# A change to a kernel

A Trainium2 kernel in raw Bass for eight cores. Each change is traced through the code before it is run; then its result is given, and at the end why.

## The inputs

From the reference program:

~~~python
D_MODEL = 1024
BATCH = 16
SEQ = 256
DEPTH = 2
DEC_BATCH = 4
DEC_SEQ = 2048
PAST_LEN = 512
GRID_W = 64
N_HEADS = 8
N_KV_HEADS = 2
HEAD_DIM = 64
GQA_GROUP = N_HEADS // N_KV_HEADS
ATTN_WIDTH = N_HEADS * HEAD_DIM
KV_WIDTH = N_KV_HEADS * HEAD_DIM
WINDOW = 128
BLOCK = 128
ROPE_BASE = 10000.0
CONV_WIDTH = 512
CHUNK = 128
GMLP_WIDTH = 1024
GMLP_GROUPS = 8
GMLP_GROUP_DIM = GMLP_WIDTH // GMLP_GROUPS
D_FF = 2816
EPS = 1e-6
NEG_INF = -1e30
N_EVEN = (DEPTH + 1) // 2
N_ODD = DEPTH // 2
N_ATTN_LAYERS = N_EVEN
EVEN_IN_WIDTH = ATTN_WIDTH + 2 * KV_WIDTH + 3 * CONV_WIDTH
kernel_name = 'hybrid_prefix_diffusion_step'
def setup_inputs(seed: int = 0) -> dict:
    key = jax.random.key(seed)
    ks = jax.random.split(key, 24)
    def nrm(k, shape, scale):
        return jax.random.normal(k, shape, jnp.float32) * scale
    D = D_MODEL
    return {
        'x_prompt': nrm(ks[0], (BATCH, SEQ, D), 1.0),
        'x_sample': nrm(ks[1], (DEC_BATCH, DEC_SEQ, D), 1.0),
        'cache_k': nrm(ks[2], (DEC_BATCH, N_ATTN_LAYERS, PAST_LEN, N_KV_HEADS, HEAD_DIM), 1.0),
        'cache_v': nrm(ks[3], (DEC_BATCH, N_ATTN_LAYERS, PAST_LEN, N_KV_HEADS, HEAD_DIM), 1.0),
        'c': nrm(ks[4], (DEC_BATCH, D), 1.0),
        'c_ctx': nrm(ks[5], (D,), 1.0),
        'ada_w': nrm(ks[6], (DEPTH, D, 6 * D), 0.5 * D ** -0.5),
        'ada_b': nrm(ks[7], (DEPTH, 6 * D), 0.02),
        'norm_mix_g': 1.0 + nrm(ks[8], (DEPTH, D), 0.05),
        'norm_ffn_g': 1.0 + nrm(ks[9], (DEPTH, D), 0.05),
        'w_in_even': nrm(ks[10], (N_EVEN, D, EVEN_IN_WIDTH), D ** -0.5),
        'q_norm_g': 1.0 + nrm(ks[11], (N_EVEN, HEAD_DIM), 0.05),
        'k_norm_g': 1.0 + nrm(ks[12], (N_EVEN, HEAD_DIM), 0.05),
        'sink_logit': nrm(ks[13], (N_EVEN, N_HEADS), 0.5),
        'short_conv_w': nrm(ks[14], (N_EVEN, 3, CONV_WIDTH), 3 ** -0.5),
        'w_out_even': nrm(ks[15], (N_EVEN, ATTN_WIDTH + CONV_WIDTH, D), (ATTN_WIDTH + CONV_WIDTH) ** -0.5),
        'w_in_odd': nrm(ks[16], (N_ODD, D, 2 * GMLP_WIDTH), D ** -0.5),
        'gmlp_norm_g': 1.0 + nrm(ks[17], (N_ODD, GMLP_WIDTH), 0.05),
        'w_spatial': nrm(ks[18], (N_ODD, GMLP_GROUPS, CHUNK, CHUNK), 0.5 * CHUNK ** -0.5),
        'b_spatial': 1.0 + nrm(ks[19], (N_ODD, GMLP_GROUPS, CHUNK), 0.1),
        'w_out_odd': nrm(ks[20], (N_ODD, GMLP_WIDTH, D), GMLP_WIDTH ** -0.5),
        'w_up': nrm(ks[21], (DEPTH, D, 2 * D_FF), D ** -0.5),
        'ffn_conv_w': nrm(ks[22], (DEPTH, 3, 2 * D_FF), 3 ** -0.5),
        'w_down': nrm(ks[23], (DEPTH, D_FF, D), D_FF ** -0.5),
    }
~~~

## The kernel

This version passes the check below. Parts that the changes do not touch are left out, as marked.

~~~python
import math
from collections import deque
from contextlib import ExitStack
import numpy as np
import concourse.bass as bass
import concourse.mybir as mybir
from concourse.bass_utils import run_bass_kernel_spmd
F32 = mybir.dt.float32
BF16 = mybir.dt.bfloat16
U8 = mybir.dt.uint8
AF = mybir.ActivationFunctionType
ALU = mybir.AluOpType
ENGINES = ("pe", "act", "dve", "pool", "sp")
class Acc:
    __slots__ = ("ap", "parts")
    def __init__(self, ap, parts):
        self.ap = ap
        self.parts = parts
    def sub(self, ap):
        return Acc(ap, self.parts)
class T:
    def __init__(self, handle, name, shape, lo=None, hi=None, psum=False):
        self.h = handle
        self.name = name
        self.shape = tuple(shape)
        self.psum = psum
        self.lo = lo
        self.hi = hi
        self.alias = []
        self.ents = []
        self.seen = {}
        self.last = -1
# ... lines 33 to 52 left out
    def whole(self):
        return self[tuple(slice(None) for _ in self.shape)]
def dram(ap):
    return Acc(ap, [])
def _overlap(b1, b2):
    for (l1, h1), (l2, h2) in zip(b1, b2):
        if h1 <= l2 or h2 <= l1:
            return False
    return True
def _covers(b1, b2):
    for (l1, h1), (l2, h2) in zip(b1, b2):
        if l1 > l2 or h1 < h2:
            return False
    return True
class Op:
    __slots__ = ("idx", "eng", "emit", "deps", "is_dma", "sig", "sem", "semval", "waits")
    def __init__(self, idx, eng, emit, is_dma):
        self.idx = idx
        self.eng = eng
        self.emit = emit
        self.deps = set()
        self.is_dma = is_dma
        self.sig = False
        self.sem = None
        self.semval = None
        self.waits = None
class Prog:
    def __init__(self, nc):
        self.nc = nc
        self.ops = []
        self.final_dmas = []
        self.tiles = []
    def place(self, name, shape, dt, base, off, limit):
        size = 4 if dt is F32 else 2
        for s in shape[1:]:
            size *= s
        assert off % 32 == 0 and off + size <= limit, (name, off, size, limit)
        t = T(self.nc.alloc_sbuf_tensor_at(name, list(shape), dt, offset=base + off), name, shape, off, off + size)
        for o in self.tiles:
            if o.lo < t.hi and t.lo < o.hi:
                o.alias.append(t)
                t.alias.append(o)
        self.tiles.append(t)
        return t
    def _inherit(self, t):
        for o in t.alias:
# ... lines 99 to 113 left out
            t.seen[o.name] = o.last
    def add(self, eng, emit, reads=(), writes=(), is_dma=False, after=()):
        op = Op(len(self.ops), eng, emit, is_dma)
        self.ops.append(op)
# ... lines 118 to 125 left out
        for (t, _) in rd + wr:
# ... lines 127 to 146 left out
        for (t, _) in rd + wr:
            t.last = op.idx
        op.deps.discard(op.idx)
        return op
    def mm(self, out, lhsT, rhs, start=True, stop=True, **kw):
        return self.add("pe", lambda e: e.matmul(out.ap, lhsT.ap, rhs.ap, start=start, stop=stop, **kw),
                        reads=[lhsT, rhs], writes=[out])
    def transpose(self, out, in_, ident):
        return self.add("pe", lambda e: e.transpose(out.ap, in_.ap, ident.ap),
                        reads=[in_, ident], writes=[out])
    def act(self, out, in_, func, bias=None, scale=None, accum_out=None):
        reads = [in_]
        kw = {}
        if bias is not None:
            if isinstance(bias, Acc):
                reads.append(bias)
                kw["bias"] = bias.ap
            else:
                kw["bias"] = bias
        if scale is not None:
            if isinstance(scale, Acc):
                reads.append(scale)
                kw["scale"] = scale.ap
            else:
                kw["scale"] = scale
        writes = [out]
        if accum_out is not None:
            writes.append(accum_out)
            kw["accum_out"] = accum_out.ap
        return self.add("act", lambda e: e.activation(out.ap, in_.ap, func, **kw), reads=reads, writes=writes)
    def tt(self, eng, out, in0, in1, op):
        return self.add(eng, lambda e: e.tensor_tensor(out.ap, in0.ap, in1.ap, op), reads=[in0, in1], writes=[out])
    def ts(self, eng, out, in0, s1, s2, op0, op1=None):
        reads = [in0]
        a1, a2 = s1, s2
        if isinstance(s1, Acc):
            reads.append(s1)
            a1 = s1.ap
        if isinstance(s2, Acc):
            reads.append(s2)
            a2 = s2.ap
        if op1 is None:
            return self.add(eng, lambda e: e.tensor_scalar(out.ap, in0.ap, a1, a2, op0), reads=reads, writes=[out])
        return self.add(eng, lambda e: e.tensor_scalar(out.ap, in0.ap, a1, a2, op0, op1), reads=reads, writes=[out])
    def stt(self, eng, out, in0, scalar, in1, op0, op1):
        reads = [in0, in1]
        sc = scalar
        if isinstance(scalar, Acc):
            reads.append(scalar)
            sc = scalar.ap
        return self.add(eng, lambda e: e.scalar_tensor_tensor(out.ap, in0.ap, sc, in1.ap, op0, op1),
                        reads=reads, writes=[out])
    def copy(self, eng, out, in_):
        if eng == "act":
            return self.add(eng, lambda e: e.copy(out.ap, in_.ap), reads=[in_], writes=[out])
        return self.add(eng, lambda e: e.tensor_copy(out.ap, in_.ap), reads=[in_], writes=[out])
    def recip(self, out, in_):
        return self.add("dve", lambda e: e.reciprocal(out.ap, in_.ap), reads=[in_], writes=[out])
    def memset(self, eng, out, val):
        return self.add(eng, lambda e: e.memset(out.ap, val), writes=[out])
    def dma(self, q, out, in_, final=False, after=()):
        op = self.add(q, lambda e: e.dma_start(out.ap, in_.ap), reads=[in_], writes=[out], is_dma=True, after=after)
        if final:
            self.final_dmas.append(op)
        return op
    def lower(self, sems):
# ... lines 213 to 218 left out
        for op in ops:
            need_c = {}
            need_d = []
            for d in op.deps:
                p = ops[d]
                if p.is_dma:
                    if d not in waited_dma[op.eng]:
                        need_d.append(d)
                else:
# ... lines 228 to 291 left out
        def _(e):
            prog.emit_engine("sp", e)
        @block.tensor
        def _(e):
            prog.emit_engine("pe", e)
        @block.scalar
        def _(e):
            prog.emit_engine("act", e)
        @block.vector
        def _(e):
            prog.emit_engine("dve", e)
        @block.gpsimd
        def _(e):
            prog.emit_engine("pool", e)
D = 1024
KC = 8
EPS = 1e-6
DFF = 2816
NFC = 22
NS_IN = 1281
NPR = 256
XW = 1672
C_SA = 1
C_SB = 771
C_P = 1158
PST = 257
USABLE = 212800
class Tok:
    def __init__(self, name, c0, n, cond, pair=False, hc0=None):
        self.name = name
        self.c0 = c0
        self.n = n
        self.cond = cond
        self.pair = pair
        self.hc0 = c0 if hc0 is None else hc0
def cols(t, k, tok, base=None):
    c0 = tok.c0 if base is None else base
    if tok.pair:
        acc = t[:, k, c0:c0 + PST + NPR]
        v = t.h[:, k, c0:c0 + 2 * PST].rearrange("p (a c) -> p a c", a=2)[:, :, 0:NPR]
        return acc.sub(v)
    return t[:, k, c0:c0 + tok.n]
def flat(t, tok):
    acc = t[:, 0:tok.n]
    if tok.pair:
        return acc.sub(t.h[:, 0:2 * NPR].rearrange("p (a c) -> p a c", a=2))
    return acc
def slab_cols(s):
    j0 = 4 * s
    j1 = min(j0 + 4, NFC)
    return j0, j1
def build():
    nc = bass.Bass("TRN2", target_bir_lowering=False)
    def din(name, shape):
        return nc.dram_tensor(name, list(shape), F32, kind="ExternalInput")
    def dout(name, shape):
        return nc.dram_tensor(name, list(shape), F32, kind="ExternalOutput")
    d_x0 = din("x_sa0", [128, KC, 384])
    d_x1 = din("x_sa1", [128, KC, 384])
    d_x2 = din("x_sb", [128, KC, 385])
# ... lines 352 to 357 left out
    d_qkv = din("w_qkv", [128, KC * 768])
# ... lines 359 to 369 left out
    d_cst = din("consts", [128, 2, 128])
# ... lines 371 to 375 left out
    P = Prog(nc)
    es = ExitStack()
    with es:
        arena = es.enter_context(nc.sbuf_tensor("arena", [128, USABLE], U8))
        base = 16512
        sems = {}
        for e in ("pe", "act", "dve", "pool"):
            sems[e] = es.enter_context(nc.semaphore("s_" + e))
        for e, n in (("sp", 16), ("pool", 12)):
            sems["dma_" + e] = [es.enter_context(nc.semaphore(f"d_{e}{i}")) for i in range(n)]
        ps_all = es.enter_context(nc.psum_tensor("ps_b", [128, 8, 512], F32))
# ... lines 387 to 389 left out
        held = set()
        def bank(hold=False):
            ids = pool_banks[0]
            while True:
                i = ids[bank_rr[0] % len(ids)]
                bank_rr[0] += 1
                if i not in held:
                    break
            if hold:
                held.add(i)
            return banks[i]
        def release(b):
            held.discard(banks.index(b))
        def use_banks(ids):
            pool_banks[0] = list(ids)
        cur = [0]
        def al(name, shape, dt=F32):
            size = 4 if dt is F32 else 2
            for s_ in shape[1:]:
                size *= s_
            t = P.place(name, shape, dt, base, cur[0], USABLE)
            cur[0] += -(-size // 32) * 32
            return t
        xT = al("xT", [128, KC, XW])
        hT = al("hT", [128, KC, XW], BF16)
# ... lines 415 to 417 left out
        rmat_bf = al("rmat_bf", [128, 128], BF16)
# ... lines 419 to 421 left out
        gmod = al("gmod", [128, 2, 2, KC, 2])
# ... lines 423 to 426 left out
        SL = cur[0]
        PB = SL + 49152
# ... lines 429 to 443 left out
            def __getitem__(self, idx):
                return self.t[:, self.off:self.off + self.n].sub(self.ap[idx])
# ... lines 446 to 451 left out
        SMALL_N = o_
        def sl(name, shape, off, dt=BF16):
            return P.place(name, shape, dt, base, SL + off, PB)
        def pb(name, shape, off, dt=F32):
            return P.place(name, shape, dt, base, PB + off, USABLE)
        w_qkv = sl("w_qkv", [128, KC, 768], 0)
# ... lines 458 to 460 left out
        h_sx = sl("h_sx", [128, KC, 129], 35904)
# ... lines 462 to 464 left out
        S = [sl("S0", [128, KC, 1024], 0), sl("S1", [128, KC, 1024], 16384), sl("S2", [128, KC, 1024], 32768)]
        ada_f = [pb(f"ada_f{i}", [128, 2, KC, 512], 16384 * i, BF16) for i in range(2)]
        mixT = pb("mixT", [128, KC, XW], 0, BF16)
        KT = pb("KT", [128, 1804], 26752, BF16)
# ... lines 469 to 473 left out
        sq0 = pb("sq0", [128, KC, 385], 38528, BF16)
        rs0 = [pb(f"rs0_{i}", [128, 385], 44704 + 1568 * i) for i in range(2)]
        tm0 = [pb("tm0_0", [128, 385], 48800), pb("tm0_1", [128, 385], 50848),
               pb("tm0_2", [128, 385], 74208), pb("tm0_3", [128, 385], 75776)]
# ... lines 478 to 481 left out
        qk_t2 = [pb(f"qk_t2{i}", [128, 386], 55968 + 7008 * i) for i in range(2)]
        qk_t3 = [pb(f"qk_t3{i}", [128, 386], 57536 + 7008 * i) for i in range(2)]
        qk_zb = [pb(f"qk_zb{i}", [128, 386], 59104 + 7008 * i, BF16) for i in range(2)]
        PT = [pb(f"PT{i}", [128, 2, 512], 52896 + 2048 * i, BF16) for i in range(4)]
        ON = [pb(f"ON{i}", [128, 4, 2, 64], 61088 + 1024 * i, BF16) for i in range(2)]
# ... lines 487 to 508 left out
        SA0 = Tok("sa0", C_SA, 384, 0)
        SA1 = Tok("sa1", C_SA + 384, 384, 0)
        SB = Tok("sb", C_SB, 385, 0)
        PP = Tok("p", C_P, 512, 1, pair=True)
        P0 = Tok("p0", C_P, NPR, 1)
        P1 = Tok("p1", C_P + PST, NPR, 1)
        SX = Tok("sx", 0, 129, 0)
        def mod_ap(l, m, k, j):
            return modv[:, l, m * KC + k:m * KC + k + 1, j]
        def ada_half(l, m, hf, wt, b):
            for fc in range(4):
                for k in range(KC):
                    P.mm(b[:, 2 * fc:2 * fc + 2], wt(k, fc), scb[:, k, :], start=(k == 0), stop=(k == KC - 1))
            c0 = m * KC + 4 * hf
            for j in range(2):
                src = b[:, 0:8].sub(b.h[:, 0:8].rearrange("p (c j) -> p c j", j=2)[:, :, j])
                P.tt("dve", modv[:, l, c0:c0 + 4, j], src, sv["adab"][:, l, c0:c0 + 4], ALU.add)
        def ada_gmod(l, which):
            gt = sv["gmix"] if which == 0 else sv["gffn"]
            for j in range(2):
                sc = modv[:, l, (1 + 3 * which) * KC:(2 + 3 * which) * KC, j]
                P.stt("dve", gmod[:, l, which, :, j], sc, 1.0, gt[:, l, :], ALU.add, ALU.mult)
        def nrm_sq(src, tok, sq):
            n = tok.n
            P.act(sq[:, :, 0:n], src[:, :, tok.c0:tok.c0 + n], AF.Square)
        def nrm_mm(tok, sq, b):
            n = tok.n
            for k in range(KC):
                P.mm(b[:, 0:n], ones_bf[:, :], sq[:, k, 0:n], start=(k == 0), stop=(k == KC - 1))
        def nrm_rs(tok, b, rs):
            n = tok.n
            P.act(rs[:, 0:n], b[:, 0:n], AF.Ln, bias=epst[:, 0:1], scale=1.0 / D)
            P.act(rs[:, 0:n], rs[:, 0:n], AF.Exp, scale=-0.5)
        def nrm_ab(l, which, tok, src, dst, rs, tms, hbase=None, light=False):
            n = tok.n
            j = tok.cond
            h0 = tok.c0 if hbase is None else hbase
            def a(k):
                eng = "pool" if light or k % 2 == 1 else "dve"
                P.tt(eng, tms[k % len(tms)][:, 0:n], src[:, k, tok.c0:tok.c0 + n], rs[:, 0:n], ALU.mult)
            def b(k):
                tm = tms[k % len(tms)]
                h_ = dst[:, k, h0:h0 + n]
                g_ = gmod[:, l, which, k:k + 1, j]
                s_ = mod_ap(l, 3 * which, k, j)
                if light or k % 2 == 0:
                    P.act(h_, tm[:, 0:n], AF.Identity, bias=s_, scale=g_)
                else:
                    P.ts("dve", h_, tm[:, 0:n], g_, s_, ALU.mult, ALU.add)
            out = [lambda: a(0), lambda: a(1)]
            for k in range(2, KC):
                out.append(lambda k=k: (a(k), b(k - 2)))
            return out + [lambda: b(KC - 2), lambda: b(KC - 1)]
        def norm_list(l, which, toks, src, dst, sq, rss, tms, hbases=None, light=False, joint=False):
            items = []
            bs = {}
            def mm_(i):
                bs[i] = bank(hold=True)
                nrm_mm(toks[i], sq, bs[i])
            def rs_(i):
                nrm_rs(toks[i], bs[i], rss[i])
                release(bs[i])
            for i, tok in enumerate(toks):
                items.append(lambda i=i: nrm_sq(src, toks[i], sq))
                if joint:
                    items.append(lambda i=i: (mm_(i), rs_(i)))
                else:
                    items.append(lambda i=i: mm_(i))
            if not joint:
                items.append(lambda: [rs_(i) for i in range(len(toks))])
            for i, tok in enumerate(toks):
                items += nrm_ab(l, which, tok, src, dst, rss[i], tms, None if hbases is None else hbases[i], light)
            return items
        def dup(dst, src):
            P.copy("pool", hT[:, :, dst:dst + 1], hT[:, :, src:src + 1])
        def oproj(slab, srcT, tok, o, l, gate_m, b, kn=KC):
            n = tok.n
            for k in range(KC):
                P.mm(flat(b, tok), slab[:, k, o * 128:(o + 1) * 128], cols(srcT, k, tok), start=(k == 0), stop=(k == KC - 1))
            P.stt("dve", cols(xT, o, tok), flat(b, tok), mod_ap(l, gate_m, o, tok.cond), cols(xT, o, tok), ALU.mult, ALU.add)
        P.memset("dve", epst.whole(), EPS)
        P.memset("dve", nhalf.whole(), -0.5)
        P.memset("dve", ones_bf.whole(), 1.0)
        P.memset("dve", bones_bf.whole(), 0.0)
        P.memset("dve", bones_bf[0:64, 0:64], 1.0)
        P.memset("dve", bones_bf[64:128, 64:128], 1.0)
        P.memset("dve", srow.whole(), 0.0)
        for cz in (0, 1157, 1414, 1671):
            P.memset("dve", hT[:, :, cz:cz + 1], 0.0)
        P.dma("sp", small.whole(), dram(d_small.ap()))
        lx0 = P.dma("sp", xT[:, :, 1:385], dram(d_x0.ap()))
        ada_src = d_ada.ap().rearrange("p l m h (k c) -> p l m h k c", k=KC)
        la1 = P.dma("pool", ada_f[0].whole(), dram(ada_src[:, 0, 1]), after=[lx0])
        la0 = P.dma("pool", ada_f[1].whole(), dram(ada_src[:, 0, 0]))
        P.dma("pool", rmat_bf.whole(), dram(d_cst.ap()[:, 0, :]))
        P.dma("pool", cosT.whole(), dram(d_cos.ap()))
        P.dma("pool", sinT.whole(), dram(d_sin.ap()))
        lq = P.dma("pool", w_qkv.whole(), dram(d_qkv.ap().rearrange("p (k c) -> p k c", k=KC)))
        P.dma("sp", xT[:, :, 385:769], dram(d_x1.ap()), after=[la0])
        P.dma("sp", xT[:, :, 771:1156], dram(d_x2.ap()), after=[lq])
        P.dma("sp", x_sx.whole(), dram(d_x4.ap()))
        P.dma("sp", xT[:, :, 1158:1671], dram(d_x3.ap()))
        cnv_src = d_cnv.ap().rearrange("p j (k c) -> p j k c", k=KC)
        for j in range(3):
            P.dma("pool", w_cj[j].whole(), dram(cnv_src[:, j]))
        P.dma("pool", ident_bf.whole(), dram(d_cst.ap()[:, 1, :]))
        P.act(scb.whole(), sv["cond"][:, :, :], AF.Silu)
        qkg = sv["qkg"]
        for ci in (0, 2):
            P.ts("dve", qkg[:, ci:ci + 1], qkg[:, ci:ci + 1], 0.125, None, ALU.mult)
        side = deque()
        def run_side(n):
            for _ in range(n):
                if side:
                    side.popleft()()
        first = norm_list(0, 0, [SA0], xT, hT, sq0, [rs0[0]], tm0)
        for f in first[0:3]:
            f()
        for (m, wt) in ((1, ada_f[0]), (0, ada_f[1])):
            for hf in range(2):
                ada_half(0, m, hf, lambda k, fc, wt=wt, hf=hf: wt[:, hf, k, fc * 128:(fc + 1) * 128], bank())
        ada_gmod(0, 0)
        for f in first[3:]:
            f()
        P.memset("dve", mixT[:, :, 1156:1158], 0.0)
        P.memset("pool", V1.whole(), 1.0)
        P.memset("pool", Vc.whole(), 1.0)
        qk_pending = deque()
        qk_it = [0]
        def qk_main(src, tok, c, t0):
            it = qk_it[0] % 2
            qk_it[0] += 1
            n = tok.n
            bz = bank(hold=t0 is None)
            for k in range(KC):
                P.mm(flat(bz, tok), w_qkv[:, k, c * 128:(c + 1) * 128], cols(src, k, tok), start=(k == 0), stop=(k == KC - 1))
            P.act(qk_sq[it][:, 0:n], bz[:, 0:n], AF.Square)
            gc = 0 if c < 4 else 1
            if t0 is not None:
                P.copy("act", qk_zb[it][:, 0:n], bz[:, 0:n])
                P.stt("dve", qk_t2[it][:, 0:n], bz[:, 0:n], qkg[:, gc:gc + 1], cosT[:, t0:t0 + n], ALU.mult, ALU.mult)
            qk_pending.append((it, tok, c, t0, bz))
        def qk_rest():
            if not qk_pending:
                return
            it, tok, c, t0, bz = qk_pending.popleft()
            n = tok.n
            gc = 0 if c < 4 else 1
            b2 = bank()
            P.mm(b2[:, 0:n], bones_bf[:, :], qk_sq[it][:, 0:n])
            rs = qk_rs[it]
            P.act(rs[:, 0:n], b2[:, 0:n], AF.Ln, bias=epst[:, 0:1], scale=1.0 / 64)
            P.act(rs[:, 0:n], rs[:, 0:n], AF.Exp, scale=-0.5)
            if t0 is not None:
                b3 = bank()
                P.mm(b3[:, 0:n], rmat_bf[:, :], qk_zb[it][:, 0:n])
                P.stt("dve", qk_t3[it][:, 0:n], b3[:, 0:n], qkg[:, 2 + gc:3 + gc], sinT[:, t0:t0 + n], ALU.mult, ALU.mult)
                P.tt("dve", qk_t2[it][:, 0:n], qk_t2[it][:, 0:n], qk_t3[it][:, 0:n], ALU.add)
                if c < 4:
                    dst = cols(mixT, c, tok)
                elif tok is SX:
                    dst = KT[:, XW:XW + n]
                else:
                    dst = KT[:, tok.c0:tok.c0 + n]
                P.tt("pool", dst, qk_t2[it][:, 0:n], rs[:, 0:n], ALU.mult)
            else:
                release(bz)
                if c < 4:
                    P.stt("dve", cols(mixT, c, tok), flat(bz, tok), qkg[:, gc:gc + 1], flat(rs, tok), ALU.mult, ALU.mult)
                else:
                    P.stt("dve", knf[:, 0:n], bz[:, 0:n], qkg[:, gc:gc + 1], rs[:, 0:n], ALU.mult, ALU.mult)
                    kv = KT[:, C_P:C_P + PST + NPR].sub(
                        KT.h[:, C_P:C_P + 2 * PST].rearrange("p (a c) -> p a c", a=2)[:, :, 0:NPR])
                    P.copy("pool", kv, flat(knf, tok))
                    P.dma("sp", dram(d_nk.ap()), knf.whole(), final=True)
        def v_unit(src, c0, nt, vb, pblk=None):
            bz = bank()
            for k in range(KC):
                P.mm(bz[0:nt, 0:128], src[:, k, c0:c0 + nt], w_qkv[:, k, 640:768], start=(k == 0), stop=(k == KC - 1))
            bv = bz[0:nt, 0:128].sub(bz.h[0:nt, 0:128].rearrange("p (h d) -> p h d", h=2))
            P.copy("act", V1[0:nt, vb, :, 0:64], bv)
            if pblk is not None:
                P.copy("dve", vst[0:nt, pblk, :], bz[0:nt, 0:128])
        cv_it = [0]
        WIN = [(1, 384), (385, 384), (771, 450), (1221, 450)]
        def conv_parts(j, wi):
            c0, n = WIN[wi]
            wt = w_cj[j if j < 3 else 1]
            it = cv_it[0] % 2
            cv_it[0] += 1
            m_, a_ = cv_m[it], cv_a[it]
            def mm3(bi):
                b = bank()
                for k in range(KC):
                    P.mm(b[:, 0:n + 2], wt[:, k, bi * 128:(bi + 1) * 128], hT[:, k, c0 - 1:c0 + n + 1],
                         start=(k == 0), stop=(k == KC - 1))
                return b
            scw = sv["scw"]
            def p0():
                b = mm3(2)
                P.copy("act", m_[:, 0:n + 2], b[:, 0:n + 2])
            def p1():
                b = mm3(1)
                P.tt("dve", m_[:, 0:n + 2], b[:, 0:n + 2], m_[:, 0:n + 2], ALU.mult)
            def p2():
                b = mm3(0)
                P.act(a_[:, 0:n], m_[:, 1:n + 1], AF.Identity, scale=scw[:, j, 1:2])
                P.stt("dve", a_[:, 0:n], m_[:, 0:n], scw[:, j, 0:1], a_[:, 0:n], ALU.mult, ALU.add)
                P.stt("dve", a_[:, 0:n], m_[:, 2:n + 2], scw[:, j, 2:3], a_[:, 0:n], ALU.mult, ALU.add)
                P.tt("dve", mixT[:, 4 + j, c0:c0 + n], b[:, 1:n + 1], a_[:, 0:n], ALU.mult)
            return [p0, p1, p2]
        def step(q, cv=None, ns=2):
            parts = deque(conv_parts(*cv)) if cv is not None else deque()
            if parts:
                parts.popleft()()
            if q is not None:
                qk_main(*q)
            if parts:
                parts.popleft()()
            run_side(ns)
            if len(qk_pending) > 1 or (q is None and qk_pending):
                qk_rest()
            if parts:
                parts.popleft()()
        ada_ld = deque([(0, m, hf) for m in (2, 3, 4, 5) for hf in range(2)] + [(1, m, hf) for m in range(6) for hf in range(2)])
        ada_in = {}
        def ada_issue(buf):
            if ada_ld and buf.name not in ada_in:
                l, m, hf = ada_ld.popleft()
                P.dma("pool", buf.whole(), dram(ada_src[:, l, m, hf]))
                ada_in[buf.name] = (l, m, hf, buf)
        def ada_use(buf, b):
            if buf.name in ada_in:
                l, m, hf, bf = ada_in.pop(buf.name)
                ada_half(l, m, hf, lambda k, fc: bf[:, k, fc * 128:(fc + 1) * 128], b)
                if hf == 1 and m in (1, 4):
                    ada_gmod(l, 0 if m == 1 else 1)
        side.extend(norm_list(0, 0, [SA1], xT, hT, sq0, [rs0[1]], tm0))
        side.append(lambda: dup(770, 768))
        for c in (4, 0, 1, 2, 3):
            step((hT, SA0, c, 0))
        for b_ in range(3):
            v_unit(hT, 1 + 128 * b_, 128, b_)
            run_side(1)
        run_side(99)
        side.extend(norm_list(0, 0, [SB], xT, hT, sq0, [rs0[0]], tm0))
        side.append(lambda: dup(769, 771))
        side.extend(norm_list(0, 0, [SX], x_sx, h_sx, sq0, [rs0[1]], tm0))
        side.append(lambda: P.copy("pool", hT[:, :, 1156:1157], h_sx[:, :, 1:2]))
        step((hT, SA1, 4, 384))
        step((hT, SA1, 0, 384), (0, 0), 3)
        step((hT, SA1, 1, 384))
        step((hT, SA1, 2, 384), (1, 0), 3)
        step((hT, SA1, 3, 384))
        for b_ in range(3):
            v_unit(hT, 385 + 128 * b_, 128, 3 + b_)
            run_side(1)
        step(None, (2, 0), 4)
        run_side(99)
        ada_issue(ada_b)
        side.extend(norm_list(0, 0, [P0, P1], xT, hT, sq0, rs0, tm0))
        step((hT, SB, 4, 768), (0, 1))
        step((hT, SB, 0, 768))
        step((hT, SB, 1, 768), (1, 1))
        step((hT, SB, 2, 768))
        step((hT, SB, 3, 768), (2, 1))
        ada_use(ada_b, bank())
        ada_issue(ada_b)
        step((h_sx, SX, 4, 1152))
        for b_ in range(3):
            v_unit(hT, 771 + 128 * b_, 128, 6 + b_)
            run_side(2)
        v_unit(h_sx, 0, 128, 9)
        v_unit(h_sx, 128, 1, 10)
        run_side(99)
        step((hT, PP, 4, None), (1, 2))
        step((hT, PP, 0, None), (1, 3))
        P.dma("pool", w_cj[1].whole(), dram(cnv_src[:, 3]))
        step((hT, PP, 1, None), (0, 2))
        ada_use(ada_b, bank())
        ada_issue(ada_b)
        step((hT, PP, 2, None), (0, 3))
        step((hT, PP, 3, None))
        for pb_ in range(4):
            v_unit(hT, (C_P if pb_ < 2 else C_P + PST) + 128 * (pb_ % 2), 128, 11 + pb_, pb_)
        qk_rest()
        P.dma("sp", dram(d_nv.ap()), vst.whole(), final=True)
        P.dma("pool", KcT.whole(), dram(d_ck.ap()))
        for h in range(2):
# ... lines 798 to 801 left out
        P.act(srow[0:1, :, :, 64], sv["sink"][0:1, :, :], AF.Exp)
        step(None, (2, 2))
        step(None, (2, 3))
        use_banks([7])
        def kcol(kb):
            return 1 + 128 * kb if kb < 6 else (771 + 128 * (kb - 6) if kb < 9 else XW + 128 * (kb - 9))
# ... lines 808 to 826 left out
        def at_S(i):
            it_, q0, qn, qw, ki, nk, kt, kc0, vt, vb, kn, mk = units[i]
            sp_ = 2 * (i % 2)
            for h in range(2):
                hs = slice(h * 64, (h + 1) * 64)
                Sb = banks[sp_ + h]
                so = Sb[0:kn, 0:4 * qn].sub(Sb.h[0:kn, 0:4 * qn].rearrange("p (a c) -> p a c", a=4))
                P.mm(so, kt[hs, kc0:kc0 + kn], mixT[hs, 0:4, q0:q0 + qn])
        def at_E(i):
            it_, q0, qn, qw, ki, nk, kt, kc0, vt, vb, kn, mk = units[i]
            sp_ = 2 * (i % 2)
            pt = PT[i % 4]
            src = Acc(ps_all[0:kn, sp_:sp_ + 2, 0:4 * qn], banks[sp_][:, :].parts + banks[sp_ + 1][:, :].parts)
            P.act(pt[0:kn, :, 0:4 * qn], src, AF.Exp)
            if mk is not None:
                for h in range(2):
                    P.tt("dve", pt[0:kn, h, :], pt[0:kn, h, :], masks[0:kn, mk, :], ALU.mult)
        def at_PV(i):
            it_, q0, qn, qw, ki, nk, kt, kc0, vt, vb, kn, mk = units[i]
            pt = PT[i % 4]
            for h in range(2):
                O = banks[4 + (2 * it_ + h) % 3]
# ... lines 849 to 855 left out
            if ki == nk - 1:
                dn, on = den[it_ % 2], ON[it_ % 2]
                for h in range(2):
                    O = banks[4 + (2 * it_ + h) % 3]
# ... lines 860 to 877 left out
        fill = deque()
        for wi in range(4):
            fill.extend(conv_parts(3, wi))
        def op_items(slab, srcT, tok, l):
            return [lambda o=o: oproj(slab, srcT, tok, o, l, 2, bank()) for o in range(KC)]
        def nf_items(tok, rs):
            return norm_list(0, 1, [tok], xT, hT, sq0, [rs], tm0, joint=True)
        last_of = {}
        for i, u in enumerate(units):
            last_of[u[0]] = i
        def ready_sa0():
            fill.extend(op_items(S_woe, mixT, SA0, 0))
            fill.extend(nf_items(SA0, rs0[0]))
        def ready_sa1():
            fill.extend(op_items(S_woe, mixT, SA1, 0))
            fill.extend(nf_items(SA1, rs0[1]))
            fill.append(lambda: dup(770, 768))
        def ready_sb():
            fill.extend(op_items(S_woe, mixT, SB, 0))
        add_after = {last_of[2]: ready_sa0, last_of[5]: ready_sa1, last_of[9]: ready_sb}
        wup_src = d_wup.ap()
        def wup_issue(l, s, slot):
            j0, j1 = slab_cols(s)
            w = 256 * (j1 - j0)
            P.dma("pool", slot[:, :, 0:w], dram(wup_src[:, l, 8192 * s:8192 * s + 8 * w].rearrange("p (k c) -> p k c", k=KC)))
        NU = len(units)
# ... lines 904 to 936 left out
        fcw = sv["fcw"]
        def ffn_unit(l, j, slab, jj, wv, c0, n, act, off, tf, pend):
            bg = bank()
            for k in range(KC):
# ... lines 941 to 957 left out
        def ffn_rest(pend):
            if pend:
                tg_, tv_, n, act, j, off = pend.pop()
                P.act(tg_[:, 0:n], tg_[:, 0:n], AF.Silu)
                P.tt("pool", act[:, j, off:off + n], tg_[:, 0:n], tv_[:, 0:n], ALU.mult)
        wdn_src = d_wdn.ap().rearrange("p l s (k c) -> p l s k c", k=NFC)
        def ffn_pass(l, wins, act, tf, wdn, down, first_outer, nxt, hook, down_hook):
            pend = []
            for s in range(6):
                j0, j1 = slab_cols(s)
                slab = S[(s + 1) % 2]
                wv = 128 * (j1 - j0)
                order = [(jj, wi) for jj in range(j1 - j0) for wi in range(2)]
                if s == 0 and first_outer:
                    order = [(jj, wi) for wi in range(2) for jj in range(j1 - j0)]
                for ui, (jj, wi) in enumerate(order):
                    c0, n, off = wins[wi]
                    ffn_unit(l, j0 + jj, slab, jj, wv, c0, n, act, off, tf, pend)
                    if ui == 0:
                        if s < 5:
                            wup_issue(l, s + 1, S[s % 2])
                        if s == 3:
                            for w_ in range(2):
                                P.dma("pool", wdn[w_].whole(), dram(wdn_src[:, l, w_]))
                    hook(s, ui)
            ffn_rest(pend)
            for s in range(4):
                wb = wdn[s % 2]
                for oo in range(2):
                    o = 2 * s + oo
                    for tok, ac, pr in down:
                        b = bank()
                        for k in range(NFC):
                            if pr:
                                lo, st = ac
                                rhs = act[:, k, lo:lo + st + NPR].sub(
                                    act.h[:, k, lo:lo + 2 * st].rearrange("p (a c) -> p a c", a=2)[:, :, 0:NPR])
                            else:
                                rhs = act[:, k, ac:ac + tok.n]
                            P.mm(flat(b, tok), wb[:, k, oo * 128:(oo + 1) * 128], rhs, start=(k == 0), stop=(k == NFC - 1))
                        P.stt("dve", cols(xT, o, tok), flat(b, tok), mod_ap(l, 5, o, tok.cond), cols(xT, o, tok),
                              ALU.mult, ALU.add)
                        down_hook(o, tok)
                if s < 2:
                    P.dma("pool", wb.whole(), dram(wdn_src[:, l, s + 2]))
                nxt(s)
        fq = deque(norm_list(0, 1, [P0, P1], xT, hT, sq0, rs0, tm0, light=True))
        def hook00(s, ui):
            if fq and not (s == 0 and ui < 1):
                fq.popleft()()
            if ui == 1:
                for buf in (ada_a, ada_b):
                    ada_use(buf, bank())
                    ada_issue(buf)
        def nxt00(s):
            if s < 2:
                wup_issue(0, s, S[1 - s])
        nohook = lambda *a: None
        ffn_pass(0, [(1, 384, 0), (385, 384, 384)], act0, tf0, wdn0, [(SA0, 0, False), (SA1, 384, False)], True,
                 nxt00, hook00, nohook)
        while fq:
            fq.popleft()()
        for buf in (ada_a, ada_b):
            ada_use(buf, bank())
        assert not ada_ld and not ada_in
        fq.extend(norm_list(1, 0, [SA0, SA1], xT, hT, n1_sq, n1_rs, n1_tm, light=True))
        wio_src = d_wio.ap().rearrange("p u (k c) -> p u k c", k=KC)
        def hook01(s, ui):
            if s >= 1 and fq:
                fq.popleft()()
        def nxt01(s):
            if s in (1, 2):
                P.dma("pool", S[2 - s].whole(), dram(wio_src[:, s - 1]))
            elif s == 3:
                P.dma("pool", S[2].whole(), dram(d_woo.ap().rearrange("p (k c) -> p k c", k=KC)))
# ... lines 1033 to 1040 left out
        SBU = Tok("sbu", C_SB, 258, 0)
        SBN = Tok("sbn", C_SB, 257, 0)
        def u_group(o, tok):
            b = bank()
            for k in range(KC):
                P.mm(flat(b, tok), slabU[:, k, o * 128:(o + 1) * 128], cols(hT, k, tok), start=(k == 0), stop=(k == KC - 1))
            P.act(cols(uT, o, tok), flat(b, tok), AF.Gelu_apprx_tanh)
        nq = deque(norm_list(1, 0, [SB3, P0, P1], xT, hT, sqg, rsg, tmg))
        for o in range(KC):
            for tok in (SA0, SA1):
                u_group(o, tok)
                for _ in range(1 if o < 4 else 2):
                    if nq:
                        nq.popleft()()
        def g_a(c0, cp):
            gv_, ssq_, vn_ = gv[cp % 2], ssq[cp % 4], vn[cp % 2]
            for half in range(2):
# ... lines 1058 to 1066 left out
            P.stt("dve", vn_[:, :], gv_[:, :], ssq_[:, 1:2], gvn[:, :], ALU.mult, ALU.mult)
        def g_b(c0, m, cp):
            vn_ = vn[cp % 2]
            for gh in range(2):
# ... lines 1071 to 1084 left out
        ng = deque()
        def n2_list(toks, rss, hbases, light=False):
            return norm_list(1, 1, toks, xT, hT, sqg, rss, tmg, hbases, light)
        gready = {3: lambda: fill.extend(op_items(slabO, uT, SA0, 1)),
# ... lines 1089 to 1116 left out
        ng.extend(n2_list([SBN], [rsg[2]], [C_SB]) + [lambda: dup(769, 771)])
        po = deque(op_items(slabO, uT, PP, 1))
        while po:
            po.popleft()()
            for _ in range(2):
                if ng:
                    ng.popleft()()
        while ng:
            ng.popleft()()
        for cz in (1028, 1285, 1542):
            P.memset("pool", hT[:, :, cz:cz + 1], 0.0)
        fq.extend(n2_list([P0, P1], rsg[0:2], [1029, 1286], light=True))
        def hook10(s, ui):
            if fq and not (s == 0 and ui < 1):
                fq.popleft()()
        def nxt10(s):
            if s < 2:
                wup_issue(1, s, S[1 - s])
        def store(o, tok):
            if tok is PP:
                P.dma("sp", dram(d_yp.ap()[:, o, :].rearrange("p (a c) -> p a c", a=2)), cols(xT, o, tok), final=True)
            else:
                t0 = {"sa0": 0, "sa1": 384, "sbo": 768}[tok.name]
                P.dma("sp", dram(d_ys.ap()[:, o, t0:t0 + tok.n]), cols(xT, o, tok), final=True)
        ffn_pass(1, [(1, 384, 0), (385, 384, 384)], act1, tf1, wdn1, [(SA0, 0, False), (SA1, 384, False)], True,
                 nxt10, hook10, store)
        while fq:
            fq.popleft()()
        SBO = Tok("sbo", C_SB, 256, 0)
        ffn_pass(1, [(771, 386, 0), (1157, 385, 386)], act1, tf1, wdn1, [(SBO, 0, False), (PP, (1029 - 771, PST), True)],
                 False, lambda ph: None, nohook, store)
        P.lower(sems)
        run_prog(nc, P)
    return nc, P
_CACHE = {}
def _consts():
# ... lines 1153 to 1165 left out
    masks = np.stack([np.tile(m_prev, (1, 4)), np.tile(m_next, (1, 4))], axis=1)
# ... lines 1167 to 1180 left out
def _fm(x):
    n = x.shape[0]
    return np.ascontiguousarray(x.T.reshape(KC, 128, n).transpose(1, 0, 2))
def _slab(w, kc):
    return np.ascontiguousarray(w.reshape(kc, 128, w.shape[1]).transpose(1, 0, 2))
def kernel(x_prompt, x_sample, cache_k, cache_v, c, c_ctx, ada_w, ada_b, norm_mix_g, norm_ffn_g,
# ... lines 1187 to 1193 left out
    nc, _ = _CACHE["nc"]
    cst, masks = _consts()
    def fm(v, nchunk):
        return np.ascontiguousarray(f(v).reshape(nchunk, 128).T)
    pair = np.arange(512).reshape(2, 4, 64).transpose(1, 0, 2).reshape(-1)
    w_in = f(w_in_even)[0]
    w_qkv = _slab(w_in[:, np.concatenate([pair, np.arange(512, 768)])], KC).reshape(128, -1)
# ... lines 1201 to 1219 left out
    def swap(g):
        return g.reshape(2, 2, 16)[:, ::-1].reshape(64)
    qg, kg = f(q_norm_g)[0], f(k_norm_g)[0]
    qkg = np.stack([np.tile(v, 2) for v in (qg, kg, swap(qg), swap(kg))], axis=1)
# ... lines 1224 to 1233 left out
    def variant(mirror):
        tap = [2, 1, 0] if mirror else [0, 1, 2]
        scw = scw_n[tap].reshape(3, 4, 128).transpose(2, 1, 0)
        fcw = fcw_n[:, tap].reshape(2, 3, 44, 128).transpose(3, 0, 2, 1)
        w = wsp[:, ::-1, ::-1] if mirror else wsp
        w_sT = np.ascontiguousarray(w.transpose(2, 0, 1))
        b = bspn[:, ::-1] if mirror else bspn
        bsp = np.ascontiguousarray(np.broadcast_to(b[None], (128, 8, 128)))
        return scw, fcw, {"w_sT": w_sT, "bsp": bsp}
# ... lines 1243 to 1291 left out
~~~

## The check

Each version is built for the chip and then run in the instruction-level simulator with its race detector on. The run must end, and the outputs must be finite and agree with the reference within bounds. A version can fail by a data race, a semaphore race, a deadlock, NaN or inf, wrong values, a read of memory that it has not written, or a refusal by the build. The simulator fills memory that was never written with NaN and refuses most reads of bytes that still belong to an earlier tile. The race detector takes semaphore waits and drains, with what follows from them, as order. Queue order serves between TensorE's matmuls and transposes, except in the row-tile case below; on another engine it does not order a compute instruction's write after an earlier compute instruction's read, whatever the distance. It also counts as data races, when nothing orders them, two engines on one PSUM bank and 32-partition quadrant, reads included; two matmuls from different row tiles of one tiling mode into one bank and quadrant; and two Pool instructions in which different Q7 cores both read or both write the same 16 partitions, the cores being counted from each operand's start partition. A wait on an engine's compute instruction covers its earlier compute instructions. Most reads of SBUF or PSUM bytes last written under another tensor's name are refused, padding included.

## Change 1, to the kernel above

~~~diff
--- before.py
+++ after.py
@@ -559,7 +559,9 @@
             for k in range(2, KC):
                 out.append(lambda k=k: (a(k), b(k - 2)))
             return out + [lambda: b(KC - 2), lambda: b(KC - 1)]
-        def norm_list(l, which, toks, src, dst, sq, rss, tms, hbases=None, light=False, joint=False):
+        def nop():
+            return None
+        def norm_list(l, which, toks, src, dst, sq, rss, tms, hbases=None, light=False, lag=2):
             items = []
             bs = {}
             def mm_(i):
@@ -570,12 +572,9 @@
                 release(bs[i])
             for i, tok in enumerate(toks):
                 items.append(lambda i=i: nrm_sq(src, toks[i], sq))
-                if joint:
-                    items.append(lambda i=i: (mm_(i), rs_(i)))
-                else:
-                    items.append(lambda i=i: mm_(i))
-            if not joint:
-                items.append(lambda: [rs_(i) for i in range(len(toks))])
+                items += [nop] * (lag - 1)
+                items.append(lambda i=i: mm_(i))
+            items.append(lambda: [rs_(i) for i in range(len(toks))])
             for i, tok in enumerate(toks):
                 items += nrm_ab(l, which, tok, src, dst, rss[i], tms, None if hbases is None else hbases[i], light)
             return items
@@ -596,16 +595,17 @@
         for cz in (0, 1157, 1414, 1671):
             P.memset("dve", hT[:, :, cz:cz + 1], 0.0)
         P.dma("sp", small.whole(), dram(d_small.ap()))
-        lx0 = P.dma("sp", xT[:, :, 1:385], dram(d_x0.ap()))
+        P.dma("sp", xT[:, :, 1:385], dram(d_x0.ap()))
         ada_src = d_ada.ap().rearrange("p l m h (k c) -> p l m h k c", k=KC)
-        la1 = P.dma("pool", ada_f[0].whole(), dram(ada_src[:, 0, 1]), after=[lx0])
-        la0 = P.dma("pool", ada_f[1].whole(), dram(ada_src[:, 0, 0]))
-        P.dma("pool", rmat_bf.whole(), dram(d_cst.ap()[:, 0, :]))
+        for m in (1, 0):
+            for hf in range(2):
+                P.dma("pool", ada_f[1 - m][:, hf], dram(ada_src[:, 0, m, hf]))
+        lq = P.dma("pool", w_qkv.whole(), dram(d_qkv.ap().rearrange("p (k c) -> p k c", k=KC)))
         P.dma("pool", cosT.whole(), dram(d_cos.ap()))
         P.dma("pool", sinT.whole(), dram(d_sin.ap()))
-        lq = P.dma("pool", w_qkv.whole(), dram(d_qkv.ap().rearrange("p (k c) -> p k c", k=KC)))
-        P.dma("sp", xT[:, :, 385:769], dram(d_x1.ap()), after=[la0])
-        P.dma("sp", xT[:, :, 771:1156], dram(d_x2.ap()), after=[lq])
+        P.dma("pool", rmat_bf.whole(), dram(d_cst.ap()[:, 0, :]))
+        P.dma("sp", xT[:, :, 385:769], dram(d_x1.ap()), after=[lq])
+        P.dma("sp", xT[:, :, 771:1156], dram(d_x2.ap()))
         P.dma("sp", x_sx.whole(), dram(d_x4.ap()))
         P.dma("sp", xT[:, :, 1158:1671], dram(d_x3.ap()))
         cnv_src = d_cnv.ap().rearrange("p j (k c) -> p j k c", k=KC)
@@ -621,15 +621,28 @@
             for _ in range(n):
                 if side:
                     side.popleft()()
-        first = norm_list(0, 0, [SA0], xT, hT, sq0, [rs0[0]], tm0)
-        for f in first[0:3]:
-            f()
-        for (m, wt) in ((1, ada_f[0]), (0, ada_f[1])):
-            for hf in range(2):
-                ada_half(0, m, hf, lambda k, fc, wt=wt, hf=hf: wt[:, hf, k, fc * 128:(fc + 1) * 128], bank())
+        nrm_sq(xT, SA0, sq0)
+        b_ = bank(hold=True)
+        nrm_mm(SA0, sq0, b_)
+        nrm_rs(SA0, b_, rs0[0])
+        release(b_)
+        tms8 = tm0 + qk_t2 + qk_t3
+        for k in range(KC):
+            P.tt("pool" if k % 3 == 2 else "dve", tms8[k][:, 0:384], xT[:, k, 1:385], rs0[0][:, 0:384], ALU.mult)
+        def first_half(m, hf):
+            wt = ada_f[1 - m]
+            ada_half(0, m, hf, lambda k, fc: wt[:, hf, k, fc * 128:(fc + 1) * 128], bank())
+        first_half(1, 0)
+        first_half(1, 1)
         ada_gmod(0, 0)
-        for f in first[3:]:
-            f()
+        for hf in range(2):
+            first_half(0, hf)
+            for k in range(4 * hf, 4 * hf + 4):
+                h_ = hT[:, k, 1:385]
+                if k % 2 == 0:
+                    P.act(h_, tms8[k][:, 0:384], AF.Identity, bias=mod_ap(0, 0, k, 0), scale=gmod[:, 0, 0, k:k + 1, 0])
+                else:
+                    P.ts("dve", h_, tms8[k][:, 0:384], gmod[:, 0, 0, k:k + 1, 0], mod_ap(0, 0, k, 0), ALU.mult, ALU.add)
         P.memset("dve", mixT[:, :, 1156:1158], 0.0)
         P.memset("pool", V1.whole(), 1.0)
         P.memset("pool", Vc.whole(), 1.0)
@@ -690,7 +703,7 @@
             if pblk is not None:
                 P.copy("dve", vst[0:nt, pblk, :], bz[0:nt, 0:128])
         cv_it = [0]
-        WIN = [(1, 384), (385, 384), (771, 450), (1221, 450)]
+        WIN = [(1, 383), (384, 385), (771, 450), (1221, 450)]
         def conv_parts(j, wi):
             c0, n = WIN[wi]
             wt = w_cj[j if j < 3 else 1]
@@ -717,19 +730,25 @@
                 P.stt("dve", a_[:, 0:n], m_[:, 2:n + 2], scw[:, j, 2:3], a_[:, 0:n], ALU.mult, ALU.add)
                 P.tt("dve", mixT[:, 4 + j, c0:c0 + n], b[:, 1:n + 1], a_[:, 0:n], ALU.mult)
             return [p0, p1, p2]
-        def step(q, cv=None, ns=2):
+        def step(q, cv=None, ns=1):
             parts = deque(conv_parts(*cv)) if cv is not None else deque()
             if parts:
                 parts.popleft()()
+                run_side(ns)
             if q is not None:
                 qk_main(*q)
+                run_side(ns)
             if parts:
                 parts.popleft()()
-            run_side(ns)
+                run_side(ns)
             if len(qk_pending) > 1 or (q is None and qk_pending):
                 qk_rest()
             if parts:
                 parts.popleft()()
+        def v_units(src, c0, vb, n, ns):
+            for b_ in range(n):
+                v_unit(src, c0 + 128 * b_, 128, vb + b_)
+                run_side(ns)
         ada_ld = deque([(0, m, hf) for m in (2, 3, 4, 5) for hf in range(2)] + [(1, m, hf) for m in range(6) for hf in range(2)])
         ada_in = {}
         def ada_issue(buf):
@@ -743,51 +762,49 @@
                 ada_half(l, m, hf, lambda k, fc: bf[:, k, fc * 128:(fc + 1) * 128], b)
                 if hf == 1 and m in (1, 4):
                     ada_gmod(l, 0 if m == 1 else 1)
+        step((hT, SA0, 4, 0))
+        step((hT, SA0, 0, 0))
         side.extend(norm_list(0, 0, [SA1], xT, hT, sq0, [rs0[1]], tm0))
         side.append(lambda: dup(770, 768))
-        for c in (4, 0, 1, 2, 3):
+        for c in (1, 2, 3):
             step((hT, SA0, c, 0))
-        for b_ in range(3):
-            v_unit(hT, 1 + 128 * b_, 128, b_)
-            run_side(1)
+        v_units(hT, 1, 0, 3, 1)
+        step(None, (0, 0), 3)
         run_side(99)
         side.extend(norm_list(0, 0, [SB], xT, hT, sq0, [rs0[0]], tm0))
         side.append(lambda: dup(769, 771))
+        step((hT, SA1, 4, 384))
+        step((hT, SA1, 0, 384), (1, 0))
+        step((hT, SA1, 1, 384))
+        step((hT, SA1, 2, 384), (2, 0))
         side.extend(norm_list(0, 0, [SX], x_sx, h_sx, sq0, [rs0[1]], tm0))
         side.append(lambda: P.copy("pool", hT[:, :, 1156:1157], h_sx[:, :, 1:2]))
-        step((hT, SA1, 4, 384))
-        step((hT, SA1, 0, 384), (0, 0), 3)
-        step((hT, SA1, 1, 384))
-        step((hT, SA1, 2, 384), (1, 0), 3)
-        step((hT, SA1, 3, 384))
-        for b_ in range(3):
-            v_unit(hT, 385 + 128 * b_, 128, 3 + b_)
-            run_side(1)
-        step(None, (2, 0), 4)
+        step((hT, SA1, 3, 384), None, 2)
+        v_units(hT, 385, 3, 3, 2)
+        step((hT, SB, 4, 768), (0, 1))
+        step((hT, SB, 0, 768), None, 2)
         run_side(99)
         ada_issue(ada_b)
         side.extend(norm_list(0, 0, [P0, P1], xT, hT, sq0, rs0, tm0))
-        step((hT, SB, 4, 768), (0, 1))
-        step((hT, SB, 0, 768))
         step((hT, SB, 1, 768), (1, 1))
         step((hT, SB, 2, 768))
         step((hT, SB, 3, 768), (2, 1))
+        step((h_sx, SX, 4, 1152))
+        v_units(hT, 771, 6, 3, 2)
+        v_unit(h_sx, 0, 128, 9)
+        run_side(2)
+        v_unit(h_sx, 128, 1, 10)
+        run_side(2)
         ada_use(ada_b, bank())
         ada_issue(ada_b)
-        step((h_sx, SX, 4, 1152))
-        for b_ in range(3):
-            v_unit(hT, 771 + 128 * b_, 128, 6 + b_)
-            run_side(2)
-        v_unit(h_sx, 0, 128, 9)
-        v_unit(h_sx, 128, 1, 10)
         run_side(99)
         step((hT, PP, 4, None), (1, 2))
         step((hT, PP, 0, None), (1, 3))
         P.dma("pool", w_cj[1].whole(), dram(cnv_src[:, 3]))
         step((hT, PP, 1, None), (0, 2))
+        step((hT, PP, 2, None), (0, 3))
         ada_use(ada_b, bank())
         ada_issue(ada_b)
-        step((hT, PP, 2, None), (0, 3))
         step((hT, PP, 3, None))
         for pb_ in range(4):
             v_unit(hT, (C_P if pb_ < 2 else C_P + PST) + 128 * (pb_ % 2), 128, 11 + pb_, pb_)
@@ -881,7 +898,7 @@
         def op_items(slab, srcT, tok, l):
             return [lambda o=o: oproj(slab, srcT, tok, o, l, 2, bank()) for o in range(KC)]
         def nf_items(tok, rs):
-            return norm_list(0, 1, [tok], xT, hT, sq0, [rs], tm0, joint=True)
+            return norm_list(0, 1, [tok], xT, hT, sq0, [rs], tm0)
         last_of = {}
         for i, u in enumerate(units):
             last_of[u[0]] = i
@@ -1003,15 +1020,16 @@
                 nxt(s)
         fq = deque(norm_list(0, 1, [P0, P1], xT, hT, sq0, rs0, tm0, light=True))
         def hook00(s, ui):
-            if fq and not (s == 0 and ui < 1):
-                fq.popleft()()
+            for _ in range(1 + ui % 2):
+                if fq and not (s == 0 and ui < 1):
+                    fq.popleft()()
             if ui == 1:
                 for buf in (ada_a, ada_b):
                     ada_use(buf, bank())
                     ada_issue(buf)
         def nxt00(s):
-            if s < 2:
-                wup_issue(0, s, S[1 - s])
+            if s in (1, 2):
+                wup_issue(0, s - 1, S[2 - s])
         nohook = lambda *a: None
         ffn_pass(0, [(1, 384, 0), (385, 384, 384)], act0, tf0, wdn0, [(SA0, 0, False), (SA1, 384, False)], True,
                  nxt00, hook00, nohook)
@@ -1127,11 +1145,12 @@
             P.memset("pool", hT[:, :, cz:cz + 1], 0.0)
         fq.extend(n2_list([P0, P1], rsg[0:2], [1029, 1286], light=True))
         def hook10(s, ui):
-            if fq and not (s == 0 and ui < 1):
-                fq.popleft()()
+            for _ in range(1 + ui % 2):
+                if fq and not (s == 0 and ui < 1):
+                    fq.popleft()()
         def nxt10(s):
-            if s < 2:
-                wup_issue(1, s, S[1 - s])
+            if s in (1, 2):
+                wup_issue(1, s - 1, S[2 - s])
         def store(o, tok):
             if tok is PP:
                 P.dma("sp", dram(d_yp.ap()[:, o, :].rearrange("p (a c) -> p a c", a=2)), cols(xT, o, tok), final=True)
~~~

### Trace

1. Hunks in order.
- `norm_list`: `joint` goes, `lag=2` comes. Each token becomes square, nop, matmul; one rsqrt item follows all tokens. Touches `sq`, `bank(hold=True)`, `rss`.
- Start DMAs: `ada_f` loads in halves, `w_qkv` earlier, `rmat_bf` last, x1 after `lq`, x2 with no `after`.
- First norm inlined, with eight temporaries `tm0 + qk_t2 + qk_t3`.
- `WIN` becomes (1,383),(384,385).
- `step` calls `run_side` up to three times; `v_units` is new; the projection schedule is reordered.
- `nf_items` loses `joint=True`.
- `hook00` and `hook10` pop two items at odd `ui`; `nxt00` and `nxt10` issue slabs one phase later.

2. Nops and `sq0`. A one-token list is sq, nop, mm, rs, then 2+6+2 items from `nrm_ab`: 14. Two tokens give 3+3+1+20 = 27, three give 9+1+30 = 40. Does a later square overwrite `sq0` before its matmul is emitted? No: `mm_(i)` precedes the square of token i+1, and lists in one deque run one after another.

3. Start DMAs. `ada_f[1 - m][:, hf]` with m=1 writes `ada_f[0]`, with m=0 `ada_f[1]`, as the old pair did. The source `ada_src[:, 0, m, hf]` has shape [128, 8, 512], and the destination without its second dim has the same shape. The index names two of four dims; `__getitem__` is left out, so its box is unseen. `_overlap` with a short box would only compare fewer dims, which is conservative, and a short box of this write covers whole trailing dims truthfully. Can the queues lock? SP waits on `lq`; the Pool DMAs in front of `lq` no longer wait on SP, so there is no cycle from these edges. Semaphore rotation lies in `lower`, left out.

4. First norm. `tms8` has 4+2+2 = 8 tiles, each at least 385 wide, used at 384. Bytes: tm0 at 48800, 50848, 74208, 75776; qk_t2 at 55968 and 62976; qk_t3 at 57536 and 64544; each is at most 1544 bytes. None overlap, nor `sq0` (38528 to 44688) nor `rs0`. Pool takes k=2 and 5, SBUF operands starting at partition 0, legal for GpSimd. Later `qk_main` writes `qk_t2` under its own name, so alias tracking has nothing to switch.

5. Modulation order. `first_half(1,0)` and `(1,1)` fill modv chunks 8..15, then `ada_gmod(0, 0)` reads exactly these. `first_half(0,0)` fills chunks 0..3 before k=0..3 read `mod_ap(0,0,k,0)`; hf=1 does 4..7. `scb` is written earlier by the Silu. The held bank is released after `nrm_rs`. All eight chunks of columns 1:385 get written.

6. New windows. Window 0 reads hT `0:385`: the zero column and SA0 only, so `step(None, (0, 0), 3)` needs nothing of SA1. Window 1 reads `383:770`, 387 columns, under 512 fp32 in a bank. Outputs are 1..383 and 384..768, without a gap. mixT column 384 for j=3 now comes from window 1; `fill` is a FIFO and holds all twelve conv items before `op_items` for SA0, so oproj reads it afterwards.

7. Is column 769 ready for window 1? It comes from `dup(769, 771)`, item 15 of the SB list. Pops: SA1/4 gives 1; SA1/0 with conv 3, total 4; SA1/1, 5; SA1/2 with conv, 8; SA1/3 with ns=2, 10; `v_units` 3×2, 16. Fifteen SB items are done before `step((hT, SB, 4, 768), (0, 1))`, with one to spare. SB's QK columns 771..1155 are written too. Only the SX list is partly open (total 19, then 21), and `run_side(99)` empties it before `h_sx` is read.

8. The P list of 27 is emptied by its `run_side(99)` before PP. QK pending: after the five SA0 steps one remains, `step(None, ...)` drains it; afterwards one stays across SA1, SB and SX. At most two entries are open, matching the two buffers. PP ends with one, taken by `qk_rest()`. `w_cj[1]` is reloaded only after (1,0)..(1,3).

9. ADA halves. Both `ada_use` calls in the projections still come before attention: m=2. `ada_issue(ada_b)` is followed by its use each time. The first hook00 use at `s=0, ui=1` is unchanged.

10. Bank holding in attention. `use_banks([7])` leaves one bank. `mm_` now takes bank 7 with hold in one fill item, and `rs_` releases it in the next. Can another `bank()` call fall between? `bank` would spin for ever, since the only id is held. The next fill item is `rs_` itself and calls none; `at_S` uses banks 0 to 3, and `at_PV` shows 4 to 6. `at_T` and the unit loop are left out. The ADA queue needs 20 uses: 2 in the projections, at most 12 in hook00 and at most 2 at its end leave at least 4 in lines not printed, which may call `bank()`. Four of them must precede the norm's second half, since `nrm_ab` needs m=3 and 4. Whether one lands exactly between the two items is not printed. This stays open as the chief risk; `joint` had excluded it.

11. FFN. Pass l starts with slab 0 in S[1]. `nxt(1)` issues (0, S[1]) and `nxt(2)` issues (1, S[0]): the same targets as before, one phase later, all ahead of the next pass. Slab 5 in S[0] was last read before the down phase, and `Prog` tracks the write after that read. The pass itself issues slab 1 into S[0] again, as before.

12. Hooks. Extra pops only advance P norms, which write hT P columns that the SA pass does not read; `while fq` drains the rest. `hook01` has 8×4+4 = 36 pops for 27 items. `nq` has 40 items and the U loop pops 4×2+4×4 = 24, past rs at item 10, so no norm bank remains held; the other 16 drain in lines left out (13 earlier).

13. Weighing. Projection counts, windows, temporaries and slab issue all close in printed lines, the tightest being column 769 at 16 pops against 15. The remaining danger is bank 7 held across two fill items, which would hang the build if an unprinted `bank()` call lands there. No printed line shows that call, so the forecast is a pass, with a build-time hang as the alternative.

Verdict before the run: it passes the check (chance of passing: 66 in 100).

### Result

The version passed the check. It also gave the right result on a Trainium2 chip.

## Why change 1 passed

A near version read memory that it had not written, or went out of bounds:

~~~text
RuntimeError: Attempt to read data for sbuf tensor tm0_0_86 (id: 50) accessed memory that's potentially conflicting with
  - wdn0_0_113 (line 90, 
~~~

From that version to this one:

~~~diff
--- before.py
+++ after.py
@@ -1021,6 +1021,7 @@
         fq = deque(norm_list(0, 1, [P0, P1], xT, hT, sq0, rs0, tm0, light=True))
         def hook00(s, ui):
-            if fq and not (s == 0 and ui < 1):
-                fq.popleft()()
+            for _ in range(1 + ui % 2):
+                if fq and not (s == 0 and ui < 1):
+                    fq.popleft()()
             if ui == 1:
                 for buf in (ada_a, ada_b):
@@ -1145,6 +1146,7 @@
         fq.extend(n2_list([P0, P1], rsg[0:2], [1029, 1286], light=True))
         def hook10(s, ui):
-            if fq and not (s == 0 and ui < 1):
-                fq.popleft()()
+            for _ in range(1 + ui % 2):
+                if fq and not (s == 0 and ui < 1):
+                    fq.popleft()()
         def nxt10(s):
             if s in (1, 2):
~~~

`ffn_pass` has a deadline: at `s == 3`, `ui == 0`, it issues `P.dma("pool", wdn[w_].whole(), ...)` before calling `hook`. The norm from `fq` must finish with temporaries under `wdn0` by then. Its P0 and P1 list has 3+3+1+20 = 27 items.

With one pop, `hook00` takes 7+8+8 = 23 items over s=0 to 2. Item 24 is then P1's `(a(6), b(4))`: `b(4)` reads `tm0[0]`, whose last writer `a(4)` ran before the DMA. That matches the message's `tm0_0` against `wdn0_0`. `Prog` can order accesses, but it cannot restore data that the load has replaced.

`for _ in range(1 + ui % 2)` gives 11+12 = 23 pops over s=0 and 1, and four more by s=2, `ui` 2, so all 27 precede the load. The rule is the code's shared space plus the checker's ban on reading another tile's bytes.

The kernel before the change had 25 items. Its late two, `b(6)` and `b(7)`, read `tm0[2]` and `tm0[3]` at 74208 and 75776, likely clear of `wdn0`, whose placement is not printed. `hook10` has the same counts; a one-pop run of it alone is not run.

The trace in hindsight. The forecast was right, but no step tested the risk that the near version hit. Step 12 is incomplete at "Extra pops only advance P norms": it checks what they write and misses that they finish all 27 items before the `wdn` load at s=3, where single pops reach 23. Step 13 is false in "The remaining danger is bank 7"; the temporaries under `wdn0` were another, and they do not "close in printed lines", since the placement of `wdn0` is not printed. The counts in steps 2, 7 and 11 hold: 27 items, 16 pops against 15, and the same slab targets. Steps 3, 10 and 12 leaned on left-out lines. The passing build settles step 10's doubt about a `bank()` call that would spin while bank 7 is held.

To carry over. When a change lengthens a queue of deferred work, count its items against the pops made before each DMA that reuses the queue's temporaries, and find which temporary the first late item reads.
